# A change to a kernel

A Trainium2 kernel in raw Bass. Each change is traced through the code before it is run; then its result is given, and at the end why.

## The inputs

From the reference program:

~~~python
D_MODEL = 1024
BATCH = 1
SEQ = 512
DEPTH = 2
CTX_LEN = 256
GRID_W = 64
BLOCK = 128
WINDOW = 128
ROPE_BASE = 10000.0
EPS = 1e-6
N_MOD = 6
D_FF = 4 * D_MODEL
A_HEADS = 4
A_HEAD_DIM = D_MODEL // 8
A_WIDTH = A_HEADS * A_HEAD_DIM
A_GATES = 4 * A_HEADS
B_HEADS = 8
B_KV_HEADS = 2
B_HEAD_DIM = D_MODEL // 16
B_WIDTH = B_HEADS * B_HEAD_DIM
B_KV_WIDTH = B_KV_HEADS * B_HEAD_DIM
AB_IN = 4 * A_WIDTH + A_GATES + B_WIDTH + 2 * B_KV_WIDTH
AB_OUT = A_WIDTH + B_WIDTH
C_HEADS = 8
C_KV_HEADS = 2
C_HEAD_DIM = D_MODEL // 8
C_WIDTH = C_HEADS * C_HEAD_DIM
C_KV_WIDTH = C_KV_HEADS * C_HEAD_DIM
C_IN = C_WIDTH + 2 * C_KV_WIDTH
D_MIX = D_MODEL
HEAD_DIM = 64
A_WIDTH_2 = A_HEADS * HEAD_DIM
A_CHUNK = 128
B_DK = 64
B_DV = 64
B_WIDTH_2 = B_HEADS * B_DV
B_CONV = 4
B_CHUNK = 64
C_HEADS_2 = 4
C_DK = 32
C_DV = 64
C_KEY = C_HEADS_2 * C_DK
C_WIDTH_2 = C_HEADS_2 * C_DV
C_RANK = 16
C_TAU = 16.0
C_CHUNK = 64
D_FF_2 = 2816
ALPHA = (2.0 * DEPTH) ** 0.25
EPS_2 = 1e-5
def setup_inputs(seed=0):
    out = dict(first_inputs(seed))
    for name, value in second_inputs(seed + 1).items():
        if name != "x":
            out[name + "_2"] = value
    return out
def setup_inputs(seed=0):
    import zlib
    import numpy as np
    out = dict(_drawn_inputs(seed))
    spreads = {}
    factors = {'norm1_g': 3.129,
     'mlstm_norm_g': 8.0,
     'swa_q_norm_g': 8.0,
     'swa_k_norm_g': 8.0,
     'swa_sink': 8.0,
     'c_q_norm_g': 8.0,
     'c_k_norm_g': 8.0,
     'sgu_ln_g_2': 8.0,
     'sgu_ln_b_2': 57.543,
     'sgu_b_2': 3.502,
     'gdn_norm_g_2': 2.838,
     'gla_gate_b_2': 8.0,
     'gla_norm_g_2': 5.131}
    for name, (base, spread) in spreads.items():
        noise = np.random.default_rng([zlib.crc32(name.encode()), seed]).standard_normal(out[name].shape)
        drawn = base * np.exp(spread * noise) if base else spread * noise
        out[name] = __import__('jax').numpy.asarray(drawn.astype(out[name].dtype))
    for name, factor in factors.items():
        out[name] = (out[name] * factor).astype(out[name].dtype)
    return out
~~~

## The kernel

This version passes the check below. Parts that the changes do not touch are left out, as marked.

~~~python
from contextlib import ExitStack
import numpy as np
import concourse.bass as bass
from concourse import mybir
F32 = mybir.dt.float32
F32R = mybir.dt.float32r
ALU = mybir.AluOpType
ACT = mybir.ActivationFunctionType
AX = mybir.AxisListType.X
P = 128
D = 1024
KD = D // P
# ... lines 13 to 25 left out
SLAB = 8
RING = 4
# ... lines 28 to 45 left out
    at, out = 0, {}
# ... lines 47 to 53 left out
def consts():
# ... lines 55 to 77 left out
    return [np.concatenate([np.asarray(a[n], np.float32) for n, _ in group], 1) for group in (SHARED, FIRST, SECOND)]
# ... lines 79 to 104 left out
ADA_FIRST = 16
ADA_LATER = [(0, m) for m in range(ADA_FIRST, 48)] + [(1, m) for m in range(48)]
ADA_SLOTS = 3
def stream():
# ... lines 109 to 117 left out
    for l in range(2):
        for f in ("f", None, "g"):
# ... lines 120 to 125 left out
            else:
                s += mlp_stream([f"{f}1_{l}", f"{f}3_{l}"], f"{f}2_{l}", FF2, PARTS[2], 2)
    return s
N_SLABS = -(-len(stream()) // SLAB)
RAW_SLABS = ADA_FIRST * KD // SLAB
class Signal:
    def __init__(self, sem):
        self.sem = sem
# ... lines 134 to 155 left out
def program(nc, xT_d, vec_d, shared_d, first_d, second_d, gup_d, sguw_d, sgub_d, crow_d, ada_d, w_d, out_d):
    with ExitStack() as ctx:
        def sb(name, cols):
            return ctx.enter_context(nc.sbuf_tensor(name, [P, cols], F32))
# ... lines 160 to 168 left out
        ring, ring_lo = with_rounded("ring", [P, RING, SLAB, P])
        ring_hi = ctx.enter_context(nc.sbuf_tensor("ring_hi", [P, RING, SLAB, P], F32R))
# ... lines 171 to 201 left out
        slab_loaded = [signal(f"slab_loaded{i}") for i in range(RING)]
        slab_used = signal("slab_used")
        hi_ready = signal("slab_high_parts_ready")
        lo_ready = signal("slab_low_parts_ready")
# ... lines 206 to 218 left out
        affine_done = signal("norm_scaled")
        xhi_ready = signal("input_high_parts_ready")
        xlo_ready = signal("input_low_parts_ready")
        hidden_ready = signal("hidden_low_parts_ready")
        tile_sq, tile_acc = signal("tile_squares_ready"), signal("tile_squares_added")
        part_add, part_sum = signal("tiles_added"), signal("tile_sums_ready")
        first_mean, first_used, var_ready = signal("first_mean_summed"), signal("first_mean_copied"), signal("variance_ready")
        def a_link(act, ins):
            ins.then_inc(act_step.sem, 1)
            act.wait_ge(act_step.sem, act_step.next("act"))
        def v_link(dve, ins):
            ins.then_inc(dve_step.sem, 1)
            dve.wait_ge(dve_step.sem, dve_step.next("dve"))
        def end_stage(eng, who):
            eng.drain().then_inc(stage.sem, 1)
            eng.wait_ge(stage.sem, stage.next(who, 3))
        class Weights:
            at = 0
            used = []
        def used_up(ins):
            ins.then_inc(slab_used.sem, 1)
            Weights.used.append((slab_used, slab_used.next("pe")))
        def high_part(out, src):
            return nc.vector.tensor_copy(out, src)
        def raw_tiles(pe, n):
            slab, pos = divmod(Weights.at, SLAB)
            assert pos + n <= SLAB
            if pos == 0:
                pe.wait_ge(slab_loaded[slab % RING].sem, 16 * (slab // RING + 1))
            Weights.at += n
            return ring[:, slab % RING, pos:pos + n, :], Weights.at % SLAB == 0
        def split_tiles(pe, n):
            slab, pos = divmod(Weights.at, SLAB)
            assert pos + n <= SLAB
            if pos == 0:
                pe.wait_ge(lo_ready.sem, slab - RAW_SLABS + 1)
# ... lines 255 to 268 stand in the diff
                return area(16384 + 512 * m, 512)
            return area(12288 + TOK * m, TOK)[:, lo:hi]
        def first_mean_pe(pe):
            pe.wait_ge(part_sum.sem, part_sum.next("pe"))
            pe.matmul(PS[:, 1, :], C("ones"), scratch[:], start=True, stop=True).then_inc(first_mean.sem, 1)
        def row_sums_pe(pe, t):
            if t["sums"] == "mean":
                (o,), ((lo, hi),) = t["outs"], t["segs"]
                pe.wait_ge(part_sum.sem, part_sum.next("pe"))
                pe.wait_ge(first_used.sem, first_used.next("pe"))
                pe.matmul(PS[:, 1, :], C("ones"), scratch[:], start=True, stop=False)
                pe.wait_ge(tile_acc.sem, tile_acc.next("pe", KD - 2))
                pe.matmul(PS[:, 0, :], C("ones"), sq_buf(t, 0, lo, hi), start=True, stop=False)
                pe.wait_ge(evac["dve"].sem, o.freed)
                pe.matmul(PS[:, 1, :], C("ones"), X[:, t["m"], lo:hi], start=False, stop=True).then_inc(sum_ready.sem, 1)
                pe.wait_ge(tile_sq.sem, tile_sq.next("pe", KD))
                pe.matmul(PS[:, 0, :], C("ones"), sq_buf(t, t["m"], lo, hi), start=False, stop=True).then_inc(sum_ready.sem, 1)
                return
            n = len(t["segs"])
            for i, (lo, hi) in enumerate(t["segs"]):
                pe.wait_ge(tile_acc.sem, tile_acc.at("pe", (KD - 3) * n + i))
                pe.matmul(PS[:, i, 0:hi - lo], C("ones"), sq_buf(t, 0, lo, hi), start=True, stop=False)
            for i, (lo, hi) in enumerate(t["segs"]):
                pe.wait_ge(tile_sq.sem, tile_sq.at("pe", (KD - 1) * n + i))
                pe.matmul(PS[:, i, 0:hi - lo], C("ones"), sq_buf(t, t["m"], lo, hi), start=False, stop=True).then_inc(sum_ready.sem, 1)
            tile_acc.advance("pe", (KD - 2) * n)
            tile_sq.advance("pe", KD * n)
        def squares_act(act, t):
            m = t["m"]
# ... lines 298 to 304 stand in the diff
                return
            for o, (lo, hi) in zip(t["outs"], t["segs"]):
                act.wait_ge(evac["dve"].sem, o.freed)
                nc.scalar.activation(sq_buf(t, m, lo, hi), X[:, m, lo:hi], ACT.Square).then_inc(tile_sq.sem, 1)
        def square_sums(dve, t, ms):
            n = len(t["segs"])
            for m in ms:
                for i, (lo, hi) in enumerate(t["segs"]):
                    dve.wait_ge(tile_sq.sem, tile_sq.at("dve", m * n + i))
                    if m >= 2:
                        dve.wait_ge(tile_acc.sem, tile_acc.at("dve", (m - 2) * n + i))
                    acc = sq_buf(t, 0, lo, hi)
                    nc.vector.tensor_tensor(acc, acc, sq_buf(t, m, lo, hi), ALU.add).then_inc(tile_acc.sem, 1)
            if KD - 2 in ms:
                tile_sq.advance("dve", n * KD)
                tile_acc.advance("dve", n * (KD - 2))
        def sums_ahead_dve(dve, t):
            m = t["m"]
            if t["sums"] == "squares":
                if m >= 2:
                    square_sums(dve, t, [m - 1])
                return
            if m == KD - 3:
                (lo, hi), = t["segs"]
                dve.wait_ge(first_mean.sem, first_mean.next("dve"))
                nc.vector.tensor_scalar(ada_extra[:], PS[:, 1, :], 1.0 / D, None, ALU.mult)
                nc.vector.tensor_scalar(mean[:], PS[:, 1, :], 2.0 / D, None, ALU.mult).then_inc(first_used.sem, 1)
                dve.wait_ge(first_used.sem, first_used.next("dve"))
                for k in range(m):
                    nc.vector.tensor_tensor(sq_buf(t, k, lo, hi), X[:, k, lo:hi], mean[:], ALU.subtract).then_inc(mean_used.sem, 1)
            if m == KD - 1:
                square_sums(dve, t, [KD - 2])
        def sums_dve(dve, t):
            m = t["m"]
            if t["sums"] == "squares":
                return
# ... lines 341 to 351 left out
            if m >= KD - 3:
                nc.vector.tensor_tensor(sq_buf(t, m, lo, hi), X[:, m, lo:hi], mean[:], ALU.subtract).then_inc(mean_used.sem, 1)
# ... lines 354 to 357 left out
        def gemm_pe(pe, tiles):
            at = 0
            while at < len(tiles):
# ... lines 361 to 366 left out
                for k in range(kt):
# ... lines 368 to 371 left out
                    for t in unit:
# ... lines 373 to 383 left out
                        if last_of_slab:
                            if k == kt - 1:
                                Weights.used.append((mm_done, t["outs"][-1].ready))
# ... lines 387 to 390 left out
        def together(tiles, n):
            tiles[0]["together"] = n
            for t in tiles[:n]:
                t["last_slab"] = tiles[n - 1]["last_slab"]
# ... lines 395 to 407 left out
        def ada_half(dve, n):
            (l, m), half = ADA_LATER[n // 2], n % 2
            w = ada_slot(n)[:]
            dve.wait_ge(ada_loaded[n % ADA_SLOTS].sem, 16 * (n // ADA_SLOTS + 1))
            def summed(s, out):
                at = ada_col(l, m, s) + half
                return nc.vector.scalar_tensor_tensor(out=out, in0=w, scalar=1.0, in1=silu_rows[s][:, 512 * half:512 * half + 512],
                                                      op0=ALU.mult, op1=ALU.mult, accum_out=small[:, at:at + 1])
            if l == 0 or m < ADA_FIRST:
                v_link(dve, summed(1, scratch[:]))
            summed(0, w).then_inc(ada_used.sem, 1)
        def ada_close(dve, l, lo, hi):
            dve.wait_ge(ada_used.sem, 2 * ADA_LATER.index((l, hi - 1)) + 2)
            step = ada_col(l, lo + 1, 0) - ada_col(l, lo, 0)
            for s in range(step // 2):
                at, out = ada_col(l, lo, s), mods[:, l, s, lo:hi]
                parts = [small[:, at + f:at + f + step * (hi - lo - 1) + 1:step] for f in range(2)]
                v_link(dve, nc.vector.tensor_tensor(out, parts[0], parts[1], ALU.add))
                v_link(dve, nc.vector.tensor_tensor(out, out, V("ada_b", 48 * l + lo, hi - lo), ALU.add))
                if lo <= 24 and hi >= 40:
                    gain(l, s, 1)
                if l == 1 and lo == 0:
                    gain(l, s, 0)
        def gain(l, s, n):
            g = V("norm1_g" if n == 0 else "norm2_g", 8 * l, 8)
            return nc.vector.scalar_tensor_tensor(out=amul[:, l, s, n, :], in0=mods[:, l, s, 24 * n + 8:24 * n + 16],
                                                  scalar=1.0, in1=g, op0=ALU.add, op1=ALU.mult)
        def ada_over(tiles, halves, per):
            for i, n in enumerate(halves):
                tiles[i // per].setdefault("ada_load", []).append(n)
                tiles[i // per + 1].setdefault("ada_sum", []).append(n)
            return -(-len(halves) // per) + 1
        def gemm_evac(eng, who, tiles):
            for i, t in enumerate(tiles + [dict(late=None), dict(late=None)]):
                if who == "act" and i >= 2 and tiles[i - 2]["late"]:
                    tiles[i - 2]["late"](eng)
# ... lines 444 to 449 stand in the diff
                    squares_act(eng, t)
                if who == "dve":
                    split_up_to(eng, t["last_slab"] + 3)
                    for n in t.get("ada_sum", []):
                        ada_half(eng, n)
                    if "ada_close" in t:
                        ada_close(eng, *t["ada_close"])
                    if "sums" in t:
                        sums_ahead_dve(eng, t)
                for o, (lo, hi) in zip(t["outs"], t["segs"]):
                    if o.who == who:
                        eng.wait_ge(mm_done.sem, o.ready)
                        width = hi - lo if t["mode"] == "F" else t["n"] * P
                        t["ev"](eng, PS[:, o.bank, 0:width], lo, hi).then_inc(evac[who].sem, 1)
                    if who == "dve" and t["post"]:
                        t["post"](eng, o, lo, hi)
                if who == "dve" and "sums" in t:
                    sums_dve(eng, t)
        banks = Banks()
        class Planned:
            at = RAW_SLABS * SLAB
        def planned(n):
            Planned.at += n
            return (Planned.at - 1) // SLAB
        def ftile(rhs, segs, who, ev, kt=KD, post=None, late=None):
            return dict(mode="F", n=1, kt=kt, segs=segs, rhs=rhs, ev=ev, post=post, late=late, outs=[banks.take(who) for _ in segs],
                        last_slab=planned(kt))
        def ttile(rhs, toks, n, who, ev):
            return dict(mode="T", n=n, kt=KD, segs=[(P * t, P * t + P) for t in toks], rhs=rhs, ev=ev, post=None, late=None,
                        outs=[banks.take(who) for _ in toks], last_slab=planned(KD * n))
        XHI = area(18464, KD, TOK, of=arena_r)
        XHI2 = area(20480, KD, SEQ, of=arena_r)
        def x_h(k, lo, hi):
            return XHI[:, k, lo:hi], H_r[:, k, lo:hi]
        def x_x(k, lo, hi):
            return XHI2[:, k, lo - CTX:hi - CTX], H_r[:, k, lo:hi]
        def xhi(second, k, lo, hi):
            return XHI2[:, k, lo - CTX:hi - CTX] if second else XHI[:, k, lo:hi]
        class Fresh:
            need, at = [], 0
        def split_tiles_of(segs):
            Fresh.need = []
            for k in range(KD):
                Fresh.at += len(segs)
                Fresh.need.append(Fresh.at)
        def split_input(dve, src, second, k, lo, hi):
            x, x_hi = src[:, k, lo:hi], xhi(second, k, lo, hi)
            high_part(x_hi, x).then_inc(xhi_ready.sem, 1)
            dve.wait_ge(xhi_ready.sem, xhi_ready.next("dve"))
            nc.vector.tensor_tensor(H_r[:, k, lo:hi], x, x_hi.bitcast(F32), ALU.subtract).then_inc(xlo_ready.sem, 1)
        def split_ahead(dve, k, per_slab):
            if k % per_slab == per_slab - 1:
                split_up_to(dve, Splits.at + 1)
        def split_dve(src, second, segs):
            def fn(dve):
                for k in range(KD):
                    for lo, hi in segs:
                        split_input(dve, src, second, k, lo, hi)
                    split_ahead(dve, k, 3)
            return fn
        def copy_act(dst, scale=1.0):
            def ev(eng, ps, lo, hi):
                return nc.scalar.activation(dst(lo, hi), ps, ACT.Copy, scale=scale)
            return ev
        def func_act(dst, func):
            def ev(eng, ps, lo, hi):
                return nc.scalar.activation(dst(lo, hi), ps, func)
            return ev
        def copy_dve(dst):
            def ev(eng, ps, lo, hi):
                return nc.vector.tensor_copy(dst(lo, hi), ps)
            return ev
        def streams(lo, hi):
            return [(s, max(lo, a), min(hi, b)) for s, a, b in ((1, 0, CTX), (0, CTX, TOK)) if max(lo, a) < min(hi, b)]
        scratch = sb("scratch", 512)
        diags = scratch
        rstd = sb("rstd", 512)
        mean = sb("mean", 512)
        ada_extra = sb("ada_extra", 512)
        silu_ctx = sb("silu_ctx", D)
        silu_rows = (con2[:, FIRST_AT["cos128"]:FIRST_AT["cos128"] + D], silu_ctx[:])
        def root(i):
            return mean if i == 1 else rstd
        def norm_act(act, segs, eps, centred, affine, summed):
            def log(i):
                lo, hi = segs[i]
                if centred:
                    return nc.scalar.activation(rstd[:], rstd[:], ACT.Ln, bias=V(eps))
                return nc.scalar.activation(root(i)[:, 0:hi - lo], PS[:, i, 0:hi - lo], ACT.Ln, bias=V(eps), scale=1.0 / D)
            def power(i):
                r = root(i)[:, 0:segs[i][1] - segs[i][0]]
                nc.scalar.activation(r, r, ACT.Exp, scale=-0.5).then_inc(std_ready.sem, 1)
            if not summed:
                for lo, hi in segs:
# ... lines 544 to 549 stand in the diff
            else:
                act.wait_ge(sum_ready.sem, sum_ready.next("act", len(segs)))
            for i in range(len(segs)):
                ins = log(i)
            a_link(act, ins)
# ... lines 555 to 560 stand in the diff
        def norm_pe(pe, segs):
            for i, (lo, hi) in enumerate(segs):
                for k in range(KD):
                    pe.wait_ge(sq_ready.sem, sq_ready.next("pe"))
                    ins = pe.matmul(PS[:, i, 0:hi - lo], C("ones"), tmp_sq[:, k, lo:hi], start=(k == 0), stop=(k == KD - 1))
                ins.then_inc(sum_ready.sem, 1)
        def norm_dve(dve, segs, centred, last):
            def centre(k):
                (lo, hi), = segs
                return nc.vector.tensor_tensor(H[:, k, lo:hi], X[:, k, lo:hi], mean[:], ALU.subtract)
            if centred:
                dve.wait_ge(sum_ready.sem, sum_ready.next("dve"))
                v_link(dve, nc.vector.scalar_tensor_tensor(out=scratch[:], in0=PS[:, 1, :], scalar=1.0 / D, in1=ada_extra[:],
                                                           op0=ALU.mult, op1=ALU.subtract))
                v_link(dve, nc.vector.tensor_tensor(scratch[:], scratch[:], scratch[:], ALU.mult))
                dve.wait_ge(sum_ready.sem, sum_ready.next("dve"))
                nc.vector.scalar_tensor_tensor(out=rstd[:], in0=PS[:, 0, :], scalar=1.0 / D, in1=scratch[:],
                                               op0=ALU.mult, op1=ALU.subtract).then_inc(var_ready.sem, 1)
                v_link(dve, nc.vector.scalar_tensor_tensor(out=mean[:], in0=PS[:, 1, :], scalar=1.0 / D, in1=ada_extra[:],
                                                           op0=ALU.mult, op1=ALU.add))
                for k in range(3):
                    ins = centre(k)
                v_link(dve, ins)
            else:
                sum_ready.advance("dve", len(segs))
            dve.wait_ge(std_ready.sem, std_ready.next("dve", len(segs)))
            def split(k, lo, hi):
                if last:
                    return
                dve.wait_ge(affine_done.sem, affine_done.next("dve"))
                split_input(dve, X if centred else H, centred, k, lo, hi)
                if hi == TOK:
                    split_ahead(dve, k, 3)
            parts = [(k, i) for k in range(KD) for i in range(len(segs))]
            lag = 1 if centred else 2
            for n, (k, i) in enumerate(parts):
                lo, hi = segs[i]
# ... lines 598 to 621 left out
        def ada_act(act):
# ... lines 623 to 633 left out
            for i in range(N_ADA):
                act.wait_ge(ada_out.sem, i + 1)
                nc.scalar.activation(ada_rows[0:2, 512 * i:512 * i + 512], PS[0:2, 2 + i, :], ACT.Copy).then_inc(ada_row.sem, 1)
        def ada_pe(pe):
            pe.wait_ge(silu_c.sem, 1)
            for i in range(N_ADA):
                for k in range(KD):
                    w, last_of_slab = raw_tiles(pe, 4)
                    ins = pe.matmul(PS[0:2, 2 + i, :], cs[:, k, :], w.rearrange("p a b -> p (a b)"), start=(k == 0), stop=(k == KD - 1))
                    if last_of_slab:
                        if k == KD - 1:
                            ins.then_inc(ada_out.sem, 1)
                            Weights.used.append((ada_out, i + 1))
# ... lines 647 to 665 left out
        def head_norm(items, at):
# ... lines 667 to 698 left out
            def dve_fn(dve):
                for i, (src, dst, _, _, _, gain, extra) in enumerate(items):
                    r = rs[i % HRS][:, 0:src.shape[-1]]
                    dve.wait_ge(hn_std.sem, hn_std.at("dve", i))
                    ins = nc.vector.scalar_tensor_tensor(out=dst, in0=src, scalar=gain, in1=r, op0=ALU.mult, op1=ALU.mult)
# ... lines 704 to 731 left out
        def attention(groups, scale, p_at, pt_at, by_diagonal):
# ... lines 733 to 817 left out
            def act_fn(act):
                for i in range(n + 4):
# ... lines 820 to 828 left out
                    if 2 <= i < n + 2:
# ... lines 830 to 836 left out
                        src = PS[:, 4:6, :].rearrange("p a b -> p (a b)")[:, 0:kt * P].rearrange("p (a b) -> p a b", a=kt)
                        nc.scalar.activation(turned[gi % 2][:, 0:kt, j * P:j * P + P], src, ACT.Copy).then_inc(at_tc.sem, 1)
# ... lines 839 to 852 left out
        def values_act(eng, ps, lo, hi):
            return nc.scalar.activation(va[:, lo // P, :, 0:P], ps.rearrange("p (h c) -> p h c", h=4), ACT.Copy)
        def ab_plan():
# ... lines 856 to 860 left out
            t.append(ttile(x_h, range(NT), 4, "act", values_act))
            t.append(ttile(x_h, range(NT), 1, "dve", copy_dve(lambda lo, hi: vb[:, lo // P, :])))
# ... lines 863 to 865 left out
        def residual(l, gate, m):
            def ev(eng, ps, lo, hi):
# ... lines 868 to 878 left out
        def split_hidden(h_hi, h, h_lo):
            def post(dve, o, lo, hi):
                dve.wait_ge(evac[o.who].sem, o.freed)
                v_link(dve, high_part(h_hi(lo, hi), h(lo, hi)))
                nc.vector.tensor_tensor(h_lo(lo, hi), h(lo, hi), h_hi(lo, hi).bitcast(F32), ALU.subtract).then_inc(hidden_ready.sem, 1)
# ... lines 884 to 894 left out
        def mlp_plans(l, segs):
# ... lines 896 to 899 left out
            def relu_sq(m):
                def ev(eng, ps, lo, hi):
                    d = h[:, m, lo - off:hi - off]
                    a_link(eng, nc.scalar.activation(d, ps, ACT.Relu))
# ... lines 904 to 929 left out
        def gates_act(act):
# ... lines 931 to 936 left out
            nc.scalar.activation(gt, PS[:, 0, 0:384].rearrange("p (t d h) -> p t d h", t=6, d=2)[:, :, :, 0:4], ACT.Copy)
            act.wait_ge(gt_ready.sem, 2)
            nc.scalar.activation(emt, PS[:, 1, 0:384].rearrange("p (t d h) -> p t d h", t=6, d=2)[:, :, :, 0:4], ACT.Exp, scale=-1.0)
        def gates_dve(dve):
# ... lines 941 to 943 left out
            v_link(dve, nc.vector.scalar_tensor_tensor(out=T1, in0=F_, scalar=0.0, in1=T1, op0=ALU.min, op1=ALU.subtract))
            def scan(dst, src, other, op, start):
                v_link(dve, nc.vector.tensor_tensor_scan(dst[0:32, :], src[0:32, :], other[0:32, :], start, op, op))
                v_link(dve, nc.vector.tensor_tensor_scan(dst[32:64, 0:CTX][:, ::-1], src[32:64, 0:CTX][:, ::-1],
                                                         other[32:64, 0:CTX][:, ::-1], start, op, op))
                v_link(dve, nc.vector.tensor_tensor_scan(dst[32:64, CTX:TOK][:, ::-1], src[32:64, CTX:TOK][:, ::-1],
                                                         other[32:64, CTX:TOK][:, ::-1], dst[32:64, 0:1], op, op))
            scan(F_, T1, T2, ALU.add, 0.0)
            nc.vector.tensor_tensor(g_, g_, F_, ALU.subtract).then_inc(gate_rows.sem, 1)
# ... lines 953 to 967 left out
        STEPS = [(i, s) for i, (_, (_, hi)) in enumerate(PASSES) for s in range(hi // P)]
        PASS_END = [max(n for n, (j, _) in enumerate(STEPS) if j == i) for i in range(len(PASSES))]
# ... lines 970 to 982 left out
        def mlstm_pe(pe):
# ... lines 984 to 1000 left out
            for n, (i, s) in enumerate(STEPS):
# ... lines 1002 to 1009 left out
                for d in range(2):
                    a, b, _ = reach(d, s, lo, hi)
# ... lines 1012 to 1041 left out
        def mlstm_dve(dve):
# ... lines 1043 to 1071 left out
            for n, (i, s) in enumerate(STEPS):
# ... lines 1073 to 1077 left out
                for d in range(2):
                    a, b, _ = reach(d, s, lo, hi)
# ... lines 1080 to 1118 left out
        def dup_act(act):
            act.wait_ge(dup_ready.sem, 1)
            for n in range(2):
                for j, (a, b) in enumerate(ALL):
                    nc.scalar.activation(kd[:, n, a:b], PS[:, 2 * n + j, 0:b - a], ACT.Copy)
        def b_groups():
            out = []
            for blk in range(NT):
# ... lines 1127 to 1132 left out
                for kv in range(2):
                    heads = [4 * kv + j for j in range(4)]
                    half = [64 * (h % 2) for h in heads]
                    def put(ps, kv=kv, blk=blk):
                        for par in range(2):
                            ins = nc.scalar.activation(H[64 * par:64 * par + 64, 4 + 2 * kv:6 + 2 * kv, blk * P:blk * P + P],
                                                       ps[:, par::2, :], ACT.Copy)
                        return ins
                    out.append(dict(q=[qb[o:o + 64, h // 2, blk * P:blk * P + P] for h, o in zip(heads, half)],
# ... lines 1142 to 1148 left out
        def c_plan():
            t = [ftile(x_h, LAT, "act", copy_act(to_lat(qc[:, m, :]))) for m in range(8)]
            t += [ftile(x_h, ALL, "dve", copy_dve(to(kc[:, m, :]))) for m in range(2)]
            t.append(ttile(x_h, range(NT), 2, "act", copy_act(lambda lo, hi: vc[:, lo // P, :])))
# ... lines 1153 to 1158 left out
        def c_groups():
            out = []
            for blk in range(NLT):
                for kv in range(2):
                    def put(ps, kv=kv, blk=blk):
                        return nc.scalar.activation(H[:, 4 * kv:4 * kv + 4, CTX + blk * P:CTX + blk * P + P], ps, ACT.Copy)
                    out.append(dict(q=[qc[:, 4 * kv + j, blk * P:blk * P + P] for j in range(4)], k=[kc[:, kv, :]] * 4,
# ... lines 1166 to 1180 left out
        def ffn_plans(l):
# ... lines 1182 to 1185 left out
            for q in range(PARTS[2]):
                up = []
                for m in range(n):
                    a = ftile(x_x, LAT, "act", lambda eng, ps, lo, hi, m=m: nc.scalar.activation(h[:, m, :], ps, ACT.Silu))
                    def times(eng, ps, lo, hi, m=m, gate_out=a["outs"][0]):
                        eng.wait_ge(evac["act"].sem, gate_out.freed)
# ... lines 1192 to 1194 left out
                def add_to(m, first):
                    def ev(eng, ps, lo, hi):
# ... lines 1197 to 1225 left out
        def in_plan(l):
# ... lines 1227 to 1229 left out
            for i, d in enumerate(dsts):
                if i < 4:
                    t.append(ftile(x_x, LAT, "act", func_act(to_lat(d), ACT.Gelu_apprx_tanh)))
                elif i < 16:
                    t.append(ftile(x_x, LAT, "act", copy_act(to_lat(d)), post=conv_dve(l, i - 4), late=conv_act(i - 4)))
                elif i < 20 or i in (24, 25):
                    t.append(ftile(x_x, LAT, "act", func_act(to_lat(d), ACT.Silu)))
                else:
                    t.append(ftile(x_x, LAT, "dve", copy_dve(to_lat(d))))
            t.append(ttile(x_x, range(NCT, NT), 2, "act", copy_act(lambda lo, hi: vg[:, lo // P - NCT, :])))
            return together(t, 4)
        def mix_plan():
            def ev_for(m):
                def ev(eng, ps, lo, hi):
# ... lines 1244 to 1257 left out
        def sgu_act(act):
# ... lines 1259 to 1266 left out
            nc.scalar.activation(vt[:, 0:2, :], PS[:, 2, :].rearrange("p (a b) -> p a b", a=2), ACT.Copy)
            nc.scalar.activation(vt[:, 2:4, :], PS[:, 3, :].rearrange("p (a b) -> p a b", a=2), ACT.Copy).then_inc(sg_tc.sem, 1)
# ... lines 1269 to 1291 left out
        def sgu_dve(dve, l):
# ... lines 1293 to 1296 left out
            for t in range(2):
                ins = nc.vector.tensor_tensor(vp_[:, t, :], vp_[:, t, :], mean[:], ALU.subtract)
# ... lines 1299 to 1320 left out
        def gla_act(act, l):
# ... lines 1322 to 1332 left out
            nc.scalar.activation(kdt, PS[:, 1, :].rearrange("p (a b) -> p a b", a=4), ACT.Copy).then_inc(ga_ktc.sem, 1)
        def gla_dve(dve, l):
            dve.wait_ge(ga_log.sem, ga_log.next("dve"))
            v_link(dve, nc.vector.scalar_tensor_tensor(out=bc, in0=bc, scalar=0.0, in1=qd_, op0=ALU.min, op1=ALU.subtract))
# ... lines 1337 to 1339 left out
            nc.vector.tensor_tensor(kdec.rearrange("p (c t) -> p c t", t=64), b3[:, :, 63:64].to_broadcast([P, 8, 64]), b3,
                                    ALU.subtract).then_inc(ga_cum.sem, 1)
# ... lines 1342 to 1394 left out
        def rows_act(act, l):
# ... lines 1396 to 1404 left out
            nc.scalar.activation(R4[32:40, :], r, ACT.Copy)
            nc.scalar.activation(R4[64:72, :], s1, ACT.Exp).then_inc(gr_r4.sem, 1)
            act.wait_ge(gr_t.sem, gr_t.next("act"))
            nc.scalar.activation(R4T, PS[:, 0, :].rearrange("p (a b) -> p a b", a=4), ACT.Copy).then_inc(gr_tc.sem, 1)
        def rows_dve(dve, l):
# ... lines 1410 to 1417 left out
            nc.vector.tensor_tensor(s1.rearrange("p (c t) -> p c t", t=P), r3[:, :, P - 1:P].to_broadcast([8, 4, P]), r3,
                                    ALU.subtract).then_inc(gr_rows.sem, 1)
            dve.wait_ge(gr_tc.sem, gr_tc.next("dve"))
            for i in range(8):
# ... lines 1422 to 1427 left out
                src = heads(PS[:, (i + 1) % 8, :])
                if i < 4:
                    nc.vector.tensor_tensor(heads(ktok[:, n, :]), src, per_head(64), ALU.mult)
                else:
                    nc.vector.tensor_tensor(heads(vtok[:, n, :]), src, per_head(0), ALU.mult)
# ... lines 1433 to 1531 left out
        def solve_act(act):
# ... lines 1533 to 1535 left out
            for g in range(2):
                act.wait_ge(so_y.sem, so_y.next("act"))
                for q in (1, 3):
                    nc.scalar.activation(Y32[quad(q), 16 * g:16 * g + 16, :], PS[quad(q), q - 1 + g, :].rearrange("p (m c) -> p m c", m=16),
                                         ACT.Copy).then_inc(so_yc.sem, 1)
            for g in range(2):
                act.wait_ge(so_off.sem, so_off.next("act"))
                nc.scalar.activation(X64[quad(1), 16 * g:16 * g + 16, 0:32], PS[quad(1), 4 + g, :].rearrange("p (m c) -> p m c", m=16),
                                     ACT.Copy, scale=-1.0).then_inc(so_offa.sem, 1)
            for r in range(4):
# ... lines 1546 to 1548 left out
                nc.scalar.activation(Y64[TOP, 8 * (r % 2):8 * (r % 2) + 8, :], PS[TOP, r, :].rearrange("p (m c) -> p m c", m=8),
                                     ACT.Copy).then_inc(so_zc.sem, 1)
            so_top.advance("act", 4)
        def solve_dve(dve):
# ... lines 1553 to 1555 left out
            for p in range(4):
# ... lines 1557 to 1559 left out
                for s in range(2):
                    h = 2 * p + s
                    for n in range(4):
                        ins = nc.vector.scalar_tensor_tensor(out=pt_of(h).chunk(n), in0=PS[:, 1 + 4 * s, P * n:P * n + P],
                                                             scalar=R4T[:, n, 32 + h:33 + h], in1=C("neg_ge"), op0=ALU.subtract, op1=ALU.add)
# ... lines 1565 to 1575 left out
            for j in range(31):
# ... lines 1577 to 1580 left out
                v_link(dve, nc.vector.tensor_tensor(XD[:, j + 1:32, 0:cols], XD[:, j + 1:32, 0:cols], o, ALU.subtract))
# ... lines 1582 to 1644 left out
        def rec_act(act):
# ... lines 1646 to 1648 left out
            for n in range(4):
# ... lines 1650 to 1652 left out
                nc.scalar.activation(uu, PS[:, 3 if n == 0 else 2, :], ACT.Copy).then_inc(re_u.sem, 1)
            re_o.advance("act", 4)
        def rec_dve(dve):
# ... lines 1656 to 1660 left out
            for n in range(4):
                if n >= 1:
                    dve.wait_ge(re_w.sem, re_w.next("dve"))
                    nc.vector.tensor_tensor(rr, vtok[:, n, :], PS[:, 0, :], ALU.subtract).then_inc(re_r.sem, 1)
# ... lines 1665 to 1671 left out
                        nc.vector.tensor_tensor(S, S, gtot[:, :, n:n + 1].to_broadcast([P, 4, P]), ALU.mult)
                        v_link(dve, nc.vector.tensor_tensor(tS, update, blocks_of, ALU.mult))
                        nc.vector.tensor_tensor(S, S, tS, ALU.add).then_inc(re_sn.sem, 1)
            dve.wait_ge(re_o.sem, re_o.next("dve", 4))
            for p in range(4):
                nc.vector.tensor_copy(Y[:, 2 + p, :], PS[:, 4 + p, :])
        gdn_norm = [head_norm([(Y[:, 2 + p, :], Y[:, 2 + p, :], "blk64", 1.0 / 64, "eps2", V("gdn_g", l), zp[:, p, :]) for p in range(4)], SC)
                    for l in range(2)]
        def rope_act(act):
            act.dma_start(con2[:, FIRST_AT["cos128"]:N_FIRST], first_d[:, FIRST_AT["cos128"]:N_FIRST]).then_inc(rope_loaded.sem, 16)
        def second_loads(l):
            def fn(act):
                if l == 0:
                    act.dma_start(con2[:, 0:N_SECOND], second_d).then_inc(small_loaded.sem, 16)
                act.dma_start(wsT, sguw_d[l]).then_inc(small_loaded.sem, 16)
                act.dma_start(bs_row[0:1, :], sgub_d[l:l + 1]).then_inc(small_loaded.sem, 16)
                act.dma_start(gup[0:16, :], gup_d[l]).then_inc(small_loaded.sem, 16)
            return fn
        stages = []
        def add(pe=None, act=None, dve=None, barrier=True):
            stages.append((pe, act, dve, barrier))
        def add_gemm(tiles, before=None):
            tiles[0]["input_ready"] = (xlo_ready, Fresh.need)
            def act_fn(e):
                if before:
                    before(e)
                gemm_evac(e, "act", tiles)
            add(lambda e: gemm_pe(e, tiles), act_fn, lambda e: gemm_evac(e, "dve", tiles), barrier="sums" not in tiles[-1])
        class Norms:
            affine = 0
        def add_norm(segs, eps, centred, affine, summed=True, before=None, last=False):
            Norms.affine += KD * len(segs)
            def dve_fn(e):
                if before:
                    before(e)
                norm_dve(e, segs, centred, last)
            add(None if summed else lambda e: norm_pe(e, segs),
# ... lines 1709 to 1715 stand in the diff
        add_gemm(ab_plan())
        add(gates_pe, gates_act, gates_dve)
        add(mlstm_pe, mlstm_act, mlstm_dve)
        add(mlstm_out_pe, mlstm_out_act, mlstm_out_dve)
        add(*qk_norm_b)
        add(rope_b[0], None, rope_b[1])
        add(dup_pe, dup_act, None)
        add(*attn_b)
        add_split(H, False, ALL)
        add_gemm(out_plan(0, ALL))
        add_norm(ALL, "eps1", False, modulate(0, 1))
        add_gemm(mlp_plans(0, ALL))
        add_norm(ALL, "eps1", False, modulate(1, 0))
        add_gemm(c_plan(), before=rope_act)
        add(*qk_norm_c)
        add(rope_c[0], None, rope_c[1])
        add(*attn_c)
        add_split(H, False, LAT)
        add_gemm(out_plan(1, LAT))
        add_norm(LAT, "eps1", False, modulate(1, 1))
        add_gemm(mlp_plans(1, LAT))
        add_split(X, True, LAT)
        for l in range(2):
            add_gemm(ffn_plans(l), before=second_loads(l))
            add_norm(LAT, "eps2", True, layer_norm_affine("ln1", l))
            add_gemm(in_plan(l))
            add(sgu_pe, sgu_act, lambda e, l=l: sgu_dve(e, l))
            add(lambda e, l=l: gla_pe(e, l), lambda e, l=l: gla_act(e, l), lambda e, l=l: gla_dve(e, l))
            add(*gla_norm[l])
            add(*l2_qk)
            add(lambda e, l=l: rows_pe(e, l), lambda e, l=l: rows_act(e, l), lambda e, l=l: rows_dve(e, l))
            add(solve_pe, solve_act, solve_dve)
            add(rec_pe, rec_act, rec_dve)
            add(*gdn_norm[l])
            add_split(H, True, LAT)
            add_gemm(mix_plan())
            add_norm(LAT, "eps2", True, layer_norm_affine("ln2", l))
            add_gemm(ffn_plans(l))
            add_norm(LAT, "eps2", True, layer_norm_affine("ln3", l), last=(l == 1))
        block = ctx.enter_context(nc.Block())
        @block.tensor
        def _(pe):
            for pe_part, _, _, barrier in stages:
                if pe_part:
                    pe_part(pe)
                if barrier:
                    end_stage(pe, "pe")
        @block.scalar
        def _(act):
            for _, act_part, _, barrier in stages:
                if act_part:
                    act_part(act)
                if barrier:
                    end_stage(act, "act")
        @block.vector
        def _(dve):
            for _, _, dve_part, barrier in stages:
                if dve_part:
# ... lines 1774 to 1786 stand in the diff
            for n in range(max(Splits.at, -(-Weights.at // SLAB))):
                if n >= RING:
                    used, count = Weights.used[n - RING]
                    sp.wait_ge(used.sem, count)
                sp.dma_start(ring[:, n % RING, :, :].rearrange("p a b -> p (a b)"), w_d[n]).then_inc(slab_loaded[n % RING].sem, 16)
            for k in range(KD):
                sp.wait_ge(affine_done.sem, Norms.affine - KD + k + 1)
                sp.dma_start(out_d[P * k:P * k + P, :], X[:, k, CTX:TOK]).then_inc(stored.sem, 16)
            sp.wait_ge(stage.sem, 3 * sum(barrier for _, _, _, barrier in stages))
            sp.wait_ge(stored.sem, 16 * KD)
def kernel(**inputs):
    import concourse.bacc as bacc
    from concourse.bass_utils import run_bass_kernel_spmd as run
    a = {k: np.ascontiguousarray(v) for k, v in inputs.items()}
    def columns(v):
        return v.reshape(-1, P).T
    def rows(v, at):
        out = np.zeros((P, v.shape[0]), np.float32)
        out[at, :] = v.T
        return out
    gb = a["ab_gate_b"][0]
    gate_rows = np.r_[0:4, 32:36]
    packed = dict(
        c=columns(a["c"]), c_ctx=columns(a["c_ctx"]), ada_b=columns(a["ada_b"]), norm1_g=columns(a["norm1_g"]),
        norm2_g=columns(a["norm2_g"]), mlstm_g=columns(a["mlstm_norm_g"]), swa_q=columns(np.tile(a["swa_q_norm_g"][0], 2)),
        swa_k=columns(np.tile(a["swa_k_norm_g"][0], 2)), c_q=columns(a["c_q_norm_g"]), c_k=columns(a["c_k_norm_g"]),
        sink=np.broadcast_to(a["swa_sink"], (P, 8)), gb_i=rows(np.r_[gb[0:4], gb[8:12]][None], gate_rows),
        gb_f=rows(np.r_[gb[4:8], gb[12:16]][None], gate_rows), ln1_g=columns(a["ln1_g_2"]), ln1_b=columns(a["ln1_b_2"]),
        ln2_g=columns(a["ln2_g_2"]), ln2_b=columns(a["ln2_b_2"]), ln3_g=columns(a["ln3_g_2"]), ln3_b=columns(a["ln3_b_2"]),
        sgu_g=columns(a["sgu_ln_g_2"]), sgu_b=columns(a["sgu_ln_b_2"]), conv=columns(a["gdn_conv_w_2"]),
        a_log=rows(a["gdn_a_log_2"], np.arange(8)), dt_b=rows(a["gdn_dt_bias_2"], np.arange(8)),
        gdn_g=np.tile(a["gdn_norm_g_2"], (1, 2)).T, gla_gb=columns(a["gla_gate_b_2"]), gla_g=np.tile(a["gla_norm_g_2"], (1, 2)).T,
        eps1=np.full((P, 1), EPS1), eps2=np.full((P, 1), EPS2), epsl=np.full((P, 1), EPSL), one=np.ones((P, 1)))
    vec = np.concatenate([np.asarray(packed[n], np.float32) for n, _ in VECS], 1)
    assert vec.shape == (P, NVEC)
    def spread(w, pieces):
        out = np.zeros((w.shape[0], P), w.dtype)
        for c, n, at in pieces:
# ... lines 1825 to 1835 left out
    w_all = np.zeros((N_SLABS, P, SLAB * P), np.float32)
# ... lines 1837 to 1840 left out
    shared, first, second = consts()
    arrays = dict(
        xT=np.concatenate([a["ctx"][0], a["x"][0]], 0).T, vec=vec, shared=shared, first=first, second=second,
# ... lines 1844 to 1847 left out
    for name, arr in arrays.items():
        arr = np.ascontiguousarray(arr)
        ins[name + "_dram"] = arr
        args.append(nc.dram_tensor(name + "_dram", arr.shape, F32, kind="ExternalInput").ap())
# ... lines 1852 to 1855 left out
~~~

## The check

Each version is built for the chip and then run in the instruction-level simulator with its race detector on. The run must end, and the outputs must be finite and agree with the reference within bounds. A version can fail by a data race, a semaphore race, a deadlock, NaN or inf, wrong values, a read of memory that it has not written, or a refusal by the build. The simulator fills memory that was never written with NaN and refuses most reads of bytes that still belong to an earlier tile. The race detector takes semaphore waits and drains, with what follows from them, as order. Queue order serves between TensorE's matmuls and transposes, except in the row-tile case below; on another engine it does not order a compute instruction's write after an earlier compute instruction's read, whatever the distance. It also counts as data races, when nothing orders them, two engines on one PSUM bank and 32-partition quadrant, reads included; two matmuls from different row tiles of one tiling mode into one bank and quadrant; and two Pool instructions in which different Q7 cores both read or both write the same 16 partitions, the cores being counted from each operand's start partition. A wait on an engine's compute instruction covers its earlier compute instructions. Most reads of SBUF or PSUM bytes last written under another tensor's name are refused, padding included.

## Change 1, to the kernel above

~~~diff
--- before.py
+++ after.py
@@ -255,14 +255,20 @@
             Weights.at += n
             return ring_hi[:, slab % RING, pos:pos + n, :], ring_lo[:, slab % RING, pos:pos + n, :], Weights.at % SLAB == 0
         class Splits:
-            at = RAW_SLABS
-            order = []
+            at = high = RAW_SLABS
+        def high_up_to(act, slab):
+            while Splits.high < min(slab, N_SLABS):
+                n = Splits.high
+                act.wait_ge(slab_loaded[n % RING].sem, 16 * (n // RING + 1))
+                nc.scalar.activation(ring_hi[:, n % RING, :, :], ring[:, n % RING, :, :], ACT.Copy).then_inc(hi_ready.sem, 1)
+                Splits.high += 1
         def split_up_to(dve, slab):
             while Splits.at < min(slab, N_SLABS):
                 n = Splits.at
-                dve.wait_ge(slab_loaded[n % RING].sem, 16 * (n // RING + 1))
-                high_part(ring_hi[:, n % RING, :, :], ring[:, n % RING, :, :]).then_inc(hi_ready.sem, 1)
-                Splits.order.append(n)
+                slot = n % RING
+                dve.wait_ge(hi_ready.sem, n - RAW_SLABS + 1)
+                nc.vector.tensor_tensor(ring_lo[:, slot, :, :], ring[:, slot, :, :], ring_hi[:, slot, :, :].bitcast(F32),
+                                        ALU.subtract).then_inc(lo_ready.sem, 1)
                 Splits.at += 1
         def sq_buf(t, m, lo, hi):
             if t["sums"] == "mean":
@@ -298,7 +304,7 @@
             if m == KD - 2:
                 nc.scalar.activation(small[:, 159:160], V("one"), ACT.Ln)
             if t["sums"] == "mean":
-                for k in range(KD - 3) if m == KD - 4 else range(m, m + 1) if m >= KD - 3 else ():
+                for k in range(KD - 2) if m == KD - 3 else range(m, m + 1) if m >= KD - 2 else ():
                     act.wait_ge(mean_used.sem, mean_used.next("act"))
                     buf = sq_buf(t, k, *t["segs"][0])
                     nc.scalar.activation(buf, buf, ACT.Square).then_inc(tile_sq.sem, 1)
@@ -444,6 +450,7 @@
                 if i >= len(tiles):
                     continue
                 if who == "act":
+                    high_up_to(eng, t["last_slab"] + 3)
                     for n in t.get("ada_load", []):
                         ada_fetch(eng, n)
                 if who == "act" and "sums" in t:
@@ -544,6 +551,7 @@
                     for k in range(KD):
                         nc.scalar.activation(tmp_sq[:, k, lo:hi], X[:, k, lo:hi], ACT.Square).then_inc(sq_ready.sem, 1)
                 nc.scalar.activation(small[:, 159:160], V("one"), ACT.Ln)
+                high_up_to(act, RAW_SLABS + 3)
             if centred:
                 sum_ready.advance("act", 2)
                 act.wait_ge(var_ready.sem, var_ready.next("act"))
@@ -555,6 +563,8 @@
             for i in range(len(segs)):
                 power(i)
             for k in range(KD):
+                if k in (1, 4):
+                    high_up_to(act, Splits.high + 1)
                 for lo, hi in segs:
                     act.wait_ge(norm_ready.sem, norm_ready.next("act"))
                     affine(act, k, lo, hi).then_inc(affine_done.sem, 1)
@@ -1709,7 +1719,7 @@
                 lambda e: norm_act(e, segs, eps, centred, affine, summed), dve_fn, barrier=last)
             split_tiles_of(segs)
         def add_split(src, second, segs):
-            add(None, None, split_dve(src, second, segs), barrier=False)
+            add(None, lambda e: (high_up_to(e, Splits.high + 1), high_up_to(e, Splits.high + 1)), split_dve(src, second, segs), barrier=False)
             split_tiles_of(segs)
         add(ada_pe, ada_act, ada_dve)
         add_norm(ALL, "eps1", False, modulate(0, 0), summed=False, before=lambda e: split_up_to(e, RAW_SLABS + 3))
@@ -1774,13 +1784,6 @@
                     dve_part(dve)
                 if barrier:
                     end_stage(dve, "dve")
-        @block.gpsimd
-        def _(pool):
-            for n in Splits.order:
-                slot = n % RING
-                pool.wait_ge(hi_ready.sem, n - RAW_SLABS + 1)
-                nc.gpsimd.tensor_tensor(ring_lo[:, slot, :, :], ring[:, slot, :, :], ring_hi[:, slot, :, :].bitcast(F32),
-                                        ALU.subtract).then_inc(lo_ready.sem, 1)
         @block.sync
         def _(sp):
             sp.dma_start(vec[:], vec_d).then_inc(vec_loaded.sem, 16)
~~~

### Trace

1. Hunks in order.
 - `Splits`: `order` goes, `high` is added. New `high_up_to` (ACT) waits `slab_loaded`, copies `ring` to `ring_hi`, increments `hi_ready`. `split_up_to` (DVE) now waits `hi_ready`, writes `ring_lo`, increments `lo_ready`.
 - `squares_act`, mean case: the batch moves from m=4 with k=0..4 to m=5 with k=0..5; singles are then m=6, 7.
 - `gemm_evac`: ACT calls `high_up_to(last_slab + 3)` per tile.
 - `norm_act`: unsummed case raises high to RAW+3; two more slabs at k=1 and k=4.
 - `add_split`: ACT gets two slabs.
 - The gpsimd block is removed, with its `hi_ready` wait and its `lo_ready` increment.

2. Removed block. Pool did the subtraction for each n in `Splits.order`. DVE now does it for each n, waiting `hi_ready >= n - RAW_SLABS + 1`. RAW_SLABS = 16*8/8 = 16, so slab 16 waits 1, slab 17 waits 2. `lo_ready` still rises by one per slab, in order, from one engine, and PE waits `slab - RAW_SLABS + 1`. The counts match.

3. Does anything overwrite a slot early? Take slab 16, slot 0, and slab 20 in the same slot. SP waits `Weights.used[16]` before the DMA of slab 20. PE reached slab 16 after `lo_ready >= 1`, DVE after `hi_ready >= 1`, ACT after its load wait. So ACT's read, DVE's reads and write, and PE's reads all precede the DMA. ACT's write of `ring_hi` slot 0 for slab 20 waits `slab_loaded[0] >= 16*6`, which follows that DMA; DVE's write follows ACT. The same chain puts slab 16's load wait before the next increment of `slab_loaded[0]`. Both race questions close on `sp.wait_ge(used.sem, count)`.

4. Operands. ACT copies fp32 SBUF to SBUF, [128, 8, 128] each side; the Trainium skill's ScalarE page gives it fp32 internal compute, and a plain copy runs there. Output is F32R, as `tensor_copy` produced. Does ACT's write round like DVE's? The skill does not say. If rounding follows the output dtype, `ring - ring_hi` uses the bytes actually stored, so the pair still sums to the weight. The DVE subtraction has matching shapes, all in SBUF. `ring` and `ring_lo` come from one `with_rounded`, whose body is left out; if they share bytes, output and first input are the same pattern exactly, and ACT's read of `ring` is already finished by the `hi_ready` wait.

5. Do the two Python counters agree? ACT is traced before DVE, but each has its own counter. Start: both 16. First norm: `split_up_to(19)` against `high_up_to(19)`. Each norm: DVE `split_ahead(k, 3)` fires at k=2 and 5; ACT at k=1 and 4. Each `add_split`: two and two. Each gemm: both reach `last_slab + 3`. Both are capped by N_SLABS. The last norm returns from `split` without splitting; ACT's calls there find high already at N_SLABS, provided the plan consumes the stream. Neither engine waits for a slab that SP omits.

6. Deadlock in the first norm? DVE waits for slabs 16..18 in `before`. ACT issues them after its squares, which need nothing from DVE; they need slabs 12..14 used, by `ada_pe`. At k=1 ACT takes slab 19, needing slab 15, the last raw one. At k=4 it takes slab 20, needing slab 16 used: that is the first `ab_plan` gemm. ACT has issued affines for k=0..3 only. PE needs lo 16 (done) and `xlo_ready` for the k values inside slab 16. The end of `ab_plan` is left out. The old code made DVE wait for slab 20 at k=5, with inputs 0..5 split, so slab 16 cannot hold k up to 7, and the first unit has several tiles. Several tiles over eight pieces give k at most 3 (two tiles), or 0..1 (four tiles).

7. Can DVE split inputs 0..3 while ACT waits? DVE's split at k=2 calls for slab 19, which ACT issued at k=1. Affines 0..3 are issued. The lag is two parts, one k, and nothing printed makes the DVE multiply of k=4 depend on anything that ACT has yet to issue. PE is not stopped by a barrier, since the norm has `barrier=last` false. Input 3 arrives, slab 16 is used, slab 20 loads, ACT resumes. This closes, with `if k in (1, 4)` having little margin.

8. Later norms. The preceding gemm ends at slab S with high S+3. k=1 takes S+3, needing S-1; k=4 takes S+4, needing S. Is S completely used? Counts of pieces are multiples of 8: ffn 2*22*8 and 8*22 make 528 = 66 slabs; tiles of kt=8 take a whole number of slabs each. S ends with its stage and its matmuls precede the norm's sums. `add_split` is the same: S+3 and S+4.

9. Gemm loop. ACT at tile i takes slab S_i+2, needing S_i-2 used. With kt=8 that is tile i-2. With kt=11 it may end inside tile i; with a four-slab ttile it is the tile's second slab. PE then needs banks freed by tiles before i, which ACT has evacuated and DVE can, its iteration i-1 needing only highs issued in ACT's iteration i-1. Slabs inside tile i are fed one by one as ACT and DVE walk the same range. In a together unit `last_slab` is the unit's last, and PE needs no evacuation within it.

10. Does any ACT wait come before the high that DVE needs? `ada_fetch` and `squares_act` follow `high_up_to` in the iteration. In squares mode ACT waits `evac["dve"]` of tile m after issuing its highs. `late` of tile i-2 precedes them, but belongs to DVE's iteration i-2.

11. Mean case. `mean_used` for k=0..4 comes from DVE's iteration m=5, after `split_up_to(S_5+3)`. The old ACT batch at m=4 would now wait for a DVE iteration whose highs ACT had yet to issue. At m=5 the highs come first. The sixth increment is `sums_dve` at m=5, after DVE evacuates tile 5; PE has its weights. Squares k=0..4 are issued before that sixth wait, so any DVE sum over them may proceed. m=6 and m=7 take one each: 6+1+1 = 8, in the same order for `tile_sq`. `square_sums` of k=6 at m=7 needs the square from m=6, fed by DVE's iteration 6. This closes.

12. Weighing. No race or missing writer was found. The riskiest access is ACT's k=4 copy in the first norm, waiting for slab 20 and through it for slab 16's use; it closes because affines 0..3 are already issued and slab 16 needs no later k. Residual doubt lies in the left-out first unit and ACT's F32R rounding. The forecast is a pass.

Verdict before the run: it passes the check (chance of passing: 86 in 100).

### Result

The version passed the check. It also gave the right result on a Trainium2 chip.

## Why change 1 passed

A near version deadlocked:

~~~text
DeadlockException: Deadlock detected!
simulate(): machine quiescent with 64 timeline(s) still parked — deadlock:
  core 0 I-10546: parked on SemWait { wait: SyncWait { sync_type: semaphore, id: 111, ant_name: Some("slab_low_parts_ready"), wait_mode: sem_ge_imm, wait_value: Some(245), wait_reg: None }, receive_overhead_ns: 29 }
~~~

From that version to this one:

~~~diff
--- before.py
+++ after.py
@@ -305,5 +305,5 @@
                 nc.scalar.activation(small[:, 159:160], V("one"), ACT.Ln)
             if t["sums"] == "mean":
-                for k in range(KD - 3) if m == KD - 4 else range(m, m + 1) if m >= KD - 3 else ():
+                for k in range(KD - 2) if m == KD - 3 else range(m, m + 1) if m >= KD - 2 else ():
                     act.wait_ge(mean_used.sem, mean_used.next("act"))
                     buf = sq_buf(t, k, *t["segs"][0])
~~~

The easiest place to break was the ACT batch of squares. In `gemm_evac`, ACT takes slabs for tile i with `high_up_to(eng, t["last_slab"] + 3)`, then runs `squares_act`. DVE in its own iteration first runs `split_up_to(eng, t["last_slab"] + 3)`, which now waits for `hi_ready`, and only then `sums_ahead_dve`. The centring of k=0..4 that increments `mean_used` stands under `if m == KD - 3`, so at tile 5.

The near version batched at `m == KD - 4`. At tile 4 ACT waits for `mean_used`. DVE at tile 5 waits for a high part that ACT issues only at its own tile 5, so each waits on the other. The parked wait is `slab_low_parts_ready` at 245. By `slab - RAW_SLABS + 1` that is slab 260: PE likely ran on and starved for the low part that DVE could not make.

With `range(KD - 2) if m == KD - 3`, ACT issues tile 5's highs before it waits. The sixth increment comes from `sums_dve` at m=5 and needs no later high. The rule, that an in-order engine must issue what its partner needs before waiting for that partner, follows from the code's waits. The message confirms the deadlock but does not print the ACT and DVE waits.

The trace in hindsight. The forecast was right. Step 11 decided it: it names the old batch at m=4 as waiting for a DVE iteration "whose highs ACT had yet to issue", which is the near version's fault, and counts 6+1+1 = 8 waits. Step 12 ranks the k=4 copy in the first norm as riskier, but both were traced. Steps 6 and 7 rest on the left-out parts of `ab_plan` and the left-out end of `norm_dve`, and infer slab 16's contents from the old schedule. Step 11 leaves part of `sums_dve` unseen, and step 9 leaves part of `gemm_pe` unseen. The result settles that the first-norm wait for slab 20 ends, and that ACT's `ring_hi` copy gives results within the check, in the simulator and on the chip.

To carry over. When a producer step moves from one engine to another inside a tile loop, list every wait that engine already makes in that loop. Check that each is met by partner work needing only items the engine has issued before that wait.
